# A change to a kernel

A Trainium2 kernel in Tile. Each change is traced through the code before it is run; then its result is given, and at the end why.

## The inputs

From the reference program:

~~~python
D_MODEL = 2048
BATCH = 1
SEQ = 256
DEPTH = 1
HEAD_DIM = 128
N_HEADS_MOBA = 8
N_HEADS_SB = 8
D_MOBA = N_HEADS_MOBA * HEAD_DIM
D_SB = N_HEADS_SB * HEAD_DIM
D_MIX = D_MOBA + D_SB
D_QKV = 3 * D_MIX
D_FF = 4 * D_MODEL
MOBA_BLOCK = 256
MOBA_TOPK = 3
MOBA_Q_CHUNK = 16
SB_Q_BLOCK = 128
ROPE_THETA = 500000.0
ROPE_DIMS = HEAD_DIM // 4
EPS = 1e-6
NEG = -1e30
kernel_name = "hymba_moba_stickbreaking_sqrelu_block"
_drawn_inputs = setup_inputs
def setup_inputs(seed: int = 0) -> dict:
    key = jax.random.key(seed)
    ks = jax.random.split(key, 12)
    f32 = jnp.float32
    x = jax.random.normal(ks[0], (BATCH, SEQ, D_MODEL), f32)
    mix_norm_g = 1.0 + 0.02 * jax.random.normal(ks[1], (DEPTH, D_MODEL), f32)
    w_in = jax.random.normal(ks[2], (DEPTH, D_MODEL, D_QKV), f32) * D_MODEL ** -0.5
    moba_out_g = 1.0 + 0.02 * jax.random.normal(ks[3], (DEPTH, D_MOBA), f32)
    sb_out_g = 1.0 + 0.02 * jax.random.normal(ks[4], (DEPTH, D_SB), f32)
    w_out = jax.random.normal(ks[5], (DEPTH, D_MIX, D_MODEL), f32) * D_MIX ** -0.5
    mlp_norm_g = 1.0 + 0.02 * jax.random.normal(ks[6], (DEPTH, D_MODEL), f32)
    w_up = jax.random.normal(ks[7], (DEPTH, D_MODEL, D_FF), f32) * D_MODEL ** -0.5
    w_down = jax.random.normal(ks[8], (DEPTH, D_FF, D_MODEL), f32) * D_FF ** -0.5
    final_norm_g = 1.0 + 0.02 * jax.random.normal(ks[9], (D_MODEL,), f32)
    return {"x": x, "mix_norm_g": mix_norm_g, "w_in": w_in, "moba_out_g": moba_out_g,
            "sb_out_g": sb_out_g, "w_out": w_out, "mlp_norm_g": mlp_norm_g,
            "w_up": w_up, "w_down": w_down, "final_norm_g": final_norm_g}
def setup_inputs(seed=0):
    import zlib
    import numpy as np
    out = dict(_drawn_inputs(seed))
    spreads = {}
    factors = {'moba_out_g': 5.659, 'sb_out_g': 5.394, 'mlp_norm_g': 3.699, 'final_norm_g': 2.786}
    for name, (base, spread) in spreads.items():
        noise = np.random.default_rng([zlib.crc32(name.encode()), seed]).standard_normal(out[name].shape)
        drawn = base * np.exp(spread * noise) if base else spread * noise
        out[name] = __import__('jax').numpy.asarray(drawn.astype(out[name].dtype))
    for name, factor in factors.items():
        out[name] = (out[name] * factor).astype(out[name].dtype)
    return out
~~~

## The kernel

This version passes the check below.

~~~python
from contextlib import ExitStack
import numpy as np
import concourse.bass as bass
import concourse.tile as tile
from concourse import mybir
from concourse._compat import with_exitstack
F32 = mybir.dt.float32
F32R = mybir.dt.float32r
AF = mybir.ActivationFunctionType
ALU = mybir.AluOpType
AX = mybir.AxisListType
P = 128
S = 256
D = 2048
DH = 128
NH = 8
DG = NH * DH
DQKV = 6 * DG
DFF = 4 * D
HALF = 16
THETA = 500000.0
EPS = 1e-6
NEG = -1e30
SCALE = DH ** -0.5
KI = 4
WARM0, WARM1 = 12, 6
CW = 512
def shape_constants():
    inv = (THETA ** (-np.arange(HALF, dtype=np.float32) / HALF)).astype(np.float32)
    ang = np.arange(S, dtype=np.float32)[None, :] * inv[:, None]
    c, s = np.cos(ang, dtype=np.float32), np.sin(ang, dtype=np.float32)
    out = np.zeros((P, 2 * S + 3 * P), np.float32)
    out[:2 * HALF, :S] = np.concatenate([c, c])
    out[:2 * HALF, S:2 * S] = np.concatenate([-s, s])
    diag = np.where(np.arange(P)[None, :] <= np.arange(P)[:, None], 0.0, NEG)
    out[:, 2 * S:2 * S + P] = diag
    out[:, 2 * S + 2 * P:] = diag
    return out
@with_exitstack
def layer(ctx: ExitStack, tc, x, mix_g, w_in, moba_g, sb_g, w_out, mlp_g, w_up, w_down, fin_g,
          consts, out):
    nc = tc.nc
    pool = lambda name, bufs=1, **k: ctx.enter_context(tc.tile_pool(name=name, bufs=bufs, **k))
    cp = pool("cp")
    rawp = pool("rawp", 3)
    hlp = pool("hlp", 3)
    acc = pool("acc", 6, space=bass.MemoryType.PSUM)
    att = pool("att", 2, space=bass.MemoryType.PSUM)
    ctx.enter_context(tc.manual_schedule())
    xs = cp.tile([P, 2, D], F32, name="xs")
    xv = x.rearrange("(t p) d -> p t d", p=P)
    grow = cp.tile([2 * HALF, P], F32, name="grow")
    gmix = cp.tile([HALF, P], F32, name="gmix")
    cst = cp.tile([P, 2 * S + 3 * P], F32, name="cst")
    cosr, sinr, dmask = cst[:32, :S], cst[:32, S:2 * S], cst[:, 2 * S:]
    def load_x(c):
        nc.sync.dma_start(xs[:, :, c * CW:(c + 1) * CW], xv[:, :, c * CW:(c + 1) * CW])
    ident = cp.tile([P, P], F32, name="ident")
    onesw = cp.tile([P, S], F32, name="onesw")
    nc.gpsimd.memset(onesw, 1.0)
    ones = onesw[:, :P]
    nc.gpsimd.affine_select(out=ident, in_=ones, pattern=[[-1, P]], compare_op=ALU.is_equal,
                            fill=0.0, base=0, channel_multiplier=1)
    mhalf = cp.tile([P, 2], F32, name="mhalf")
    nc.gpsimd.memset(mhalf, -0.5)
    items = []
    for h in range(2):
        for kind in ("q", "v", "k"):
            base = 3 * DG + {"q": 0, "k": 1, "v": 2}[kind] * DG + h * CW
            items += [("b" + kind, h, j, w_in, j * KI * P, base) for j in range(4)]
    for h in range(2):
        for kind in ("q", "v", "k"):
            base = {"q": 0, "k": 1, "v": 2}[kind] * DG + h * CW
            items += [("a" + kind, h, j, w_in, j * KI * P, base) for j in range(4)]
    for g in (1, 0):
        for c in (0, 2):
            items += [("o", (g, n), j, w_out, g * DG + j * KI * P, n * CW) for j in range(2) for n in (c, c + 1)]
    for hf in range(2):
        for c in range(8):
            items += [("u", (hf, c), j, w_up, j * KI * P, hf * 4096 + c * CW) for j in range(4)]
        for c in range(4):
            items += [("d", (hf, c), j, w_down, hf * 4096 + j * KI * P, c * CW) for j in range(8)]
    raws, parts = {}, {}
    def fetch(i):
        if i >= len(items):
            return
        _, _, _, w, k0, c0 = items[i]
        raw = rawp.tile([P, KI, CW], F32, name="raw")
        raws[i] = raw
        src = w[k0:k0 + KI * P, c0:c0 + CW].rearrange("(k p) c -> p k c", p=P)
        step = 1 if i == 0 else KI
        for k in range(0, KI, step):
            nc.sync.dma_start(raw[:, k:k + step], src[:, k:k + step])
    def split_hi(i, ks=slice(0, KI)):
        if i >= len(items):
            return
        if i not in parts:
            parts[i] = (hlp.tile([P, KI, CW], F32R, name="wh"), hlp.tile([P, KI, CW], F32R, name="wl"))
        nc.scalar.activation(parts[i][0][:, ks], raws[i][:, ks], AF.Copy)
    def split_lo(i, ks=slice(0, KI)):
        if i >= len(items):
            return
        wh, wl = parts[i]
        nc.vector.tensor_sub(wl[:, ks], raws[i][:, ks], wh[:, ks].bitcast(F32))
    def split_k(i, k, n=1):
        split_hi(i, slice(k, k + n))
        split_lo(i, slice(k, k + n))
    def rms_scale(r, ss, n):
        nc.vector.tensor_scalar(r, ss, 1.0 / n, EPS, op0=ALU.mult, op1=ALU.add)
        nc.gpsimd.tensor_tensor(r, r, mhalf[:, :r.shape[-1]], op=ALU.pow)
    junk = cp.tile([P, CW], F32, name="junk")
    g48 = cp.tile([P, 48], F32, name="g48")
    actT = cp.tile([P, 16, 2 * S], F32R, name="actT")
    def to_columns(src, gcol, kts, between=None):
        ps = [att.tile([P, 512], F32, name="att") for _ in range(2)]
        for n, k in enumerate(kts):
            for t in range(2):
                c = n // 2 * S + t * P
                nc.tensor.transpose(ps[n % 2][:, c:c + P], src[:, t, k * P:(k + 1) * P], ident)
        for n, k in enumerate(kts):
            g = g48[:, gcol + k:gcol + k + 1]
            src_ps = ps[n % 2][:, n // 2 * S:(n // 2 + 1) * S]
            hi, lo = actT[:, k, 0:S], actT[:, k, S:2 * S]
            nc.scalar.activation(hi, src_ps, AF.Copy, scale=g)
            nc.vector.scalar_tensor_tensor(lo, src_ps, g, hi.bitcast(F32), op0=ALU.mult, op1=ALU.subtract)
            if between:
                between(n)
    load_x(0)
    nc.scalar.dma_start(gmix, mix_g.rearrange("(k p) -> k p", p=P))
    for i in range(3):
        fetch(i)
        load_x(i + 1)
    ss1 = cp.tile([P, 2, 4], F32, name="ss1")
    r1 = cp.tile([P, 2], F32, name="r1")
    r1b = cp.tile([P, S], F32, name="r1b")
    def x_piece(c, n):
        def between(k):
            if k % 2:
                for j in range(k - 1, k + 1, n):
                    split_k(c, j, n)
        to_columns(xs, 0, list(range(4 * c, 4 * c + 4)), between)
    def x_square(c):
        for t in range(2):
            nc.scalar.activation(junk, xs[:, t, c * CW:(c + 1) * CW], AF.Square, accum_out=ss1[:, t, c:c + 1])
    def x_scale():
        nc.vector.tensor_reduce(r1, ss1, axis=AX.X, op=ALU.add)
        rms_scale(r1, r1, D)
        for t in range(2):
            nc.vector.tensor_scalar(junk[:, t * P:(t + 1) * P], ident, r1[:, t:t + 1], None, op0=ALU.mult)
    def x_spread():
        ps = att.tile([P, 512], F32, name="att")
        for t in range(2):
            nc.tensor.matmul(ps[:, t * P:(t + 1) * P], ones, junk[:, t * P:(t + 1) * P], start=True, stop=True)
        nc.scalar.copy(r1b, ps[:, :S])
    idle = acc.tile([P, 512], F32, name="acc")
    def warm(n):
        for _ in range(n):
            nc.tensor.transpose(idle[:, :P], ident, ident)
    nc.scalar.copy(junk[:, :1], mhalf[:, :1])
    warm(WARM0)
    gps = att.tile([P, 512], F32, name="att")
    nc.tensor.transpose(gps[:, :16], gmix, ident[:16, :16])
    nc.vector.tensor_copy(g48[:, :16], gps[:, :16])
    x_piece(0, 1)
    warm(WARM1)
    def small_operands():
        nc.scalar.dma_start(grow[0:16], mlp_g.rearrange("(k p) -> k p", p=P))
        nc.scalar.dma_start(grow[16:24], moba_g.rearrange("(k p) -> k p", p=P))
        nc.scalar.dma_start(grow[24:32], sb_g.rearrange("(k p) -> k p", p=P))
        nc.scalar.dma_start(cst, consts)
    def gains():
        ps = att.tile([P, 512], F32, name="att")
        nc.tensor.transpose(ps[:, :32], grow, ident[:32, :32])
        nc.vector.tensor_copy(g48[:, 16:48], ps[:, :32])
    def w_stationary(i, ps, j, nj, done):
        wh, wl = parts.pop(i)
        mk = [(m, k) for m in range(4) for k in range(KI)]
        if i < 3:
            mk = [(m, k) for k in range(KI) for m in range(4)]
        for n, (m, k) in enumerate(mk):
            kt = j * KI + k
            first, last = j == 0 and k == 0, j == nj - 1 and k == KI - 1
            nc.tensor.matmul(ps[m], wh[:, k, m * P:(m + 1) * P], actT[:, kt, :], start=first, stop=False)
            nc.tensor.matmul(ps[m][:, S:2 * S], wl[:, k, m * P:(m + 1) * P], actT[:, kt, 0:S],
                             start=False, stop=last)
            if last:
                done(m)
            if n == (3 if i < 3 else 7):
                yield
    def x_part(i, ps, j, nj, xT, k0, t, done):
        wh, wl = parts[i]
        for k in range(KI):
            kt = k0 + j * KI + k
            first, last = j == 0 and k == 0, j == nj - 1 and k == KI - 1
            hi, lo = xT[:, kt, t * P:(t + 1) * P], xT[:, kt, S + t * P:S + (t + 1) * P]
            nc.tensor.matmul(ps[t], hi, wh[:, k, :], start=first, stop=False)
            nc.tensor.matmul(ps[t], hi, wl[:, k, :], start=False, stop=False)
            nc.tensor.matmul(ps[t], lo, wh[:, k, :], start=False, stop=last)
        if last:
            done(t)
    def x_stationary(i, ps, j, nj, xT, k0, done):
        for t in range(2):
            x_part(i, ps, j, nj, xT, k0, t, done)
            if t == 0:
                yield
        parts.pop(i)
    LOOK = 2
    hooks = {}
    def at(slot, f, *a):
        hooks.setdefault(slot, []).append((f, a))
    def run_hooks(slot):
        for f, a in hooks.pop(slot, []):
            f(*a)
    state = {"i": 0}
    def step(work):
        i = state["i"]
        state["i"] += 1
        fetch(i + 3)
        h0, h1 = slice(0, KI // 2), slice(KI // 2, KI)
        ahead = i + LOOK if i >= LOOK else len(items)
        if i > LOOK:
            split_hi(ahead, h0)
        for _ in work(i):
            run_hooks(2 * i)
            split_hi(ahead, h1 if i > LOOK else slice(0, KI))
            split_lo(ahead, h0)
        run_hooks(2 * i + 1)
        split_lo(ahead, h1)
        del raws[i]
    for c in range(3):
        at(2 * c, x_piece, c + 1, 2)
    at(5, small_operands)
    for c in range(4):
        at((4, 5, 7, 9)[c], x_square, c)
    at(10, gains)
    at(10, x_scale)
    at(12, x_spread)
    with ExitStack() as phase:
        qkvp = phase.enter_context(tc.tile_pool(name="qkvp", bufs=2))
        aw = phase.enter_context(tc.tile_pool(name="aw", bufs=2))
        op = phase.enter_context(tc.tile_pool(name="op", bufs=1))
        oT = op.tile([P, 16, 2 * S], F32R, name="oT")
        osq = op.tile([P, S], F32, name="osq")
        rg = op.tile([P, 2, 2], F32, name="rg")
        def qk_out(dst, ps, m):
            low = aw.tile([P, S], F32, name="low")
            nc.scalar.copy(low, ps[:, S:2 * S])
            nc.vector.tensor_add(dst[:, m, :], ps[:, 0:S], low)
        def qk_scale(dst, m, rope):
            if rope:
                rot = aw.tile([32, 2, S], F32, name="rot", bufs=1)
                nc.vector.stream_shuffle(rot[:, 0], dst[:32, m, :], [(r + HALF) % 32 for r in range(32)])
                nc.vector.tensor_mul(rot[:, 0], rot[:, 0], sinr)
                nc.vector.tensor_mul(rot[:, 1], dst[:32, m, :], cosr)
                nc.vector.tensor_add(dst[:32, m, :], rot[:, 0], rot[:, 1])
            nc.gpsimd.tensor_mul(dst[:, m, :], dst[:, m, :], r1b)
        def scores(qT, kT, m):
            ps = att.tile([P, 512], F32, name="att")
            nc.tensor.matmul(ps[:, 0:P], qT[:, m, 0:P], kT[:, m, 0:P], start=True, stop=True)
            nc.tensor.matmul(ps[:, P:3 * P], qT[:, m, P:S], kT[:, m, :], start=True, stop=True)
            return ps
        def probs_sb(qT, kT, m, box):
            ps = scores(qT, kT, m)
            a = aw.tile([P, 3 * P], F32, name="prob", bufs=4)
            s = aw.tile([P, 3 * P], F32, name="stay")
            c = aw.tile([P, 3 * P], F32, name="cum")
            nc.scalar.activation(a, ps[:, :3 * P], AF.Sigmoid, scale=SCALE)
            nc.scalar.activation(s, ps[:, :3 * P], AF.Sigmoid, scale=-SCALE)
            for b in (0, 2):
                blk = slice(b * P, (b + 1) * P)
                nc.gpsimd.affine_select(out=a[:, blk], in_=a[:, blk], pattern=[[-1, P]], compare_op=ALU.is_gt,
                                        fill=0.0, base=0, channel_multiplier=1)
                nc.gpsimd.affine_select(out=s[:, blk], in_=s[:, blk], pattern=[[-1, P]], compare_op=ALU.is_gt,
                                        fill=1.0, base=0, channel_multiplier=1)
            for lo, hi in ((0, P), (P, 3 * P)):
                nc.vector.tensor_tensor_scan(c[:, lo:hi][:, ::-1], s[:, lo:hi][:, ::-1], onesw[:, :hi - lo], 1.0,
                                             op0=ALU.mult, op1=ALU.mult)
            n = 3 * P - 1
            nc.vector.tensor_mul(a[:, :n], a[:, :n], c[:, 1:])
            box[m] = a
        def probs_moba(qT, kT, m, box):
            ps = scores(qT, kT, m)
            a = aw.tile([P, 3 * P], F32, name="prob", bufs=4)
            st = aw.tile([P, 4], F32, name="st")
            nc.vector.scalar_tensor_tensor(a, ps[:, :3 * P], SCALE, dmask, op0=ALU.mult, op1=ALU.add)
            for t, (lo, hi) in enumerate(((0, P), (P, 3 * P))):
                nc.vector.tensor_reduce(st[:, t:t + 1], a[:, lo:hi], axis=AX.X, op=ALU.max, negate=True)
                nc.scalar.activation(a[:, lo:hi], a[:, lo:hi], AF.Exp, bias=st[:, t:t + 1],
                                     accum_out=st[:, 2 + t:3 + t])
            nc.vector.reciprocal(st[:, 2:4], st[:, 2:4])
            for t, (lo, hi) in enumerate(((0, P), (P, 3 * P))):
                nc.vector.tensor_scalar(a[:, lo:hi], a[:, lo:hi], st[:, 2 + t:3 + t], None, op0=ALU.mult)
            box[m] = a
        def turn(m, box, tbox):
            a = box.pop(m)
            ps = att.tile([P, 512], F32, name="att")
            for b in range(3):
                nc.tensor.transpose(ps[:, b * P:(b + 1) * P], a[:, b * P:(b + 1) * P], ident)
            aT = aw.tile([P, 3 * P], F32, name="aT")
            nc.scalar.copy(aT, ps[:, :3 * P])
            tbox[m] = aT
        def values(g, h, m, vs, tbox):
            aT = tbox.pop(m)
            e = g * NH + h * 4 + m
            col = slice(m * P, (m + 1) * P)
            ps = att.tile([P, 512], F32, name="att")
            nc.tensor.matmul(ps[:, :S], vs[:, 0, col], aT[:, :S], start=True, stop=False)
            nc.tensor.matmul(ps[:, P:S], vs[:, 1, col], aT[:, S:3 * P], start=False, stop=True)
            gain = g48[:, 32 + e:33 + e]
            hi, lo = oT[:, e, 0:S], oT[:, e, S:2 * S]
            fresh = h == 0 and m == 0
            sq = osq if fresh else aw.tile([P, S], F32, name="sq")
            nc.scalar.activation(hi, ps[:, :S], AF.Copy, scale=gain)
            nc.scalar.activation(sq, ps[:, :S], AF.Square)
            nc.vector.scalar_tensor_tensor(lo, ps[:, :S], gain, hi.bitcast(F32), op0=ALU.mult, op1=ALU.subtract)
            if not fresh:
                nc.gpsimd.tensor_add(osq, osq, sq)
        def group_scale(g):
            ps = att.tile([P, 512], F32, name="att")
            for t in range(2):
                nc.tensor.matmul(ps[:, t:t + 1], osq[:, t * P:(t + 1) * P], ones[:, 0:1], start=True, stop=True)
            nc.vector.tensor_copy(rg[:, g, :], ps[:, 0:2])
            rms_scale(rg[:, g, :], rg[:, g, :], DG)
        for gi, (g, h) in enumerate(((1, 0), (1, 1), (0, 0), (0, 1))):
            rope = g == 0
            gap, d1, d2 = (3, 4, 5) if gi == 3 else (4, 5, 7)
            qT = qkvp.tile([P, 4, S], F32, name="qT")
            kT = qkvp.tile([P, 4, S], F32, name="kT")
            vs = qkvp.tile([P, 2, CW], F32, name="vs")
            def v_out(t):
                if t == 0:
                    nc.scalar.activation(vs[:, 0, :], ps[0], AF.Copy, scale=r1[:, 0:1])
                else:
                    nc.vector.tensor_scalar(vs[:, 1, :], ps[1], r1[:, 1:2], None, op0=ALU.mult)
            def head_out(kind, m):
                dst = qT if kind == "q" else kT
                qk_out(dst, ps[m], m)
                if kind == "q":
                    at(2 * state["i"] + (6 if gi == 0 else 0) + 2 * m, qk_scale, dst, m, rope)
                elif m == 0:
                    qk_scale(dst, m, rope)
                else:
                    at(2 * state["i"] + gap * m - 1, qk_scale, dst, m, rope)
            for kind in "qvk":
                ps = [acc.tile([P, 512], F32, name="acc") for _ in range(2 if kind == "v" else 4)]
                for j in range(4):
                    if kind == "v":
                        step(lambda i: x_stationary(i, ps, j, 4, actT, 0, v_out))
                    else:
                        step(lambda i: w_stationary(i, ps, j, 4, lambda m: head_out(kind, m)))
            box, tbox = {}, {}
            i0 = 2 * state["i"]
            probs = probs_moba if g == 0 else probs_sb
            for m in range(4):
                at(i0 + 2 + gap * m, probs, qT, kT, m, box)
                at(i0 + 2 + gap * m + d1, turn, m, box, tbox)
                at(i0 + 2 + gap * m + d2, values, g, h, m, vs, tbox)
            if h == 1:
                at(i0 + 2 + gap * 3 + d2 + 2, group_scale, g)
        ssx = op.tile([P, 2, 4], F32, name="ssx")
        def o_out(g, c, ps, t):
            cs = slice(c * CW, (c + 1) * CW)
            nc.vector.scalar_tensor_tensor(xs[:, t, cs], ps[t], rg[:, g, t:t + 1], xs[:, t, cs],
                                           op0=ALU.mult, op1=ALU.add)
            if g == 0:
                nc.scalar.activation(junk[:, :CW], xs[:, t, cs], AF.Square, accum_out=ssx[:, t, c:c + 1])
        for g in (1, 0):
            for c in (0, 2):
                ps = [[acc.tile([P, 512], F32, name="acc") for _ in range(2)] for _ in range(2)]
                for j in range(2):
                    for n in range(2):
                        step(lambda i: x_stationary(i, ps[n], j, 2, oT, g * NH,
                                                    lambda t: o_out(g, c + n, ps[n], t)))
                        if g == 0 and j == 1:
                            at(2 * state["i"], to_columns, xs, 16, list(range(4 * (c + n), 4 * (c + n) + 4)))
        r2 = cp.tile([P, 2], F32, name="r2")
        nc.vector.tensor_reduce(r2, ssx, axis=AX.X, op=ALU.add)
        nc.vector.tensor_scalar(r2, r2, 1.0 / D, EPS, op0=ALU.mult, op1=ALU.add)
        nc.vector.reciprocal(r2, r2)
    mp = pool("mp")
    mw = pool("mw", 3)
    fgb = mp.tile([P, D], F32, name="fgb")
    def load_fgb():
        nc.scalar.dma_start(fgb, fin_g.rearrange("(o d) -> o d", o=1).to_broadcast([P, D]))
    at(2 * state["i"] + 16, load_fgb)
    uT = mp.tile([P, 32, 2 * S], F32R, name="uT")
    ssf = mp.tile([P, 2, 4], F32, name="ssf")
    rf = mp.tile([P, 2], F32, name="rf")
    def up_out(ps, f):
        low = mw.tile([P, S], F32, name="ulow")
        u = mw.tile([P, S], F32, name="u")
        hi, lo = uT[:, f, 0:S], uT[:, f, S:2 * S]
        nc.scalar.copy(low, ps[:, S:2 * S])
        nc.vector.tensor_add(u, ps[:, 0:S], low)
        nc.vector.scalar_tensor_tensor(u, u, 0.0, u, op0=ALU.max, op1=ALU.mult)
        nc.scalar.activation(hi, u, AF.Copy)
        nc.gpsimd.tensor_sub(lo, u, hi.bitcast(F32))
    def d_out(hf, c, ps, t):
        cs = slice(c * CW, (c + 1) * CW)
        nc.vector.scalar_tensor_tensor(xs[:, t, cs], ps[t], r2[:, t:t + 1], xs[:, t, cs],
                                       op0=ALU.mult, op1=ALU.add)
        if hf == 1:
            nc.scalar.activation(junk[:, :CW], xs[:, t, cs], AF.Square, accum_out=ssf[:, t, c:c + 1])
            if c < 3:
                nc.vector.tensor_mul(xs[:, t, cs], xs[:, t, cs], fgb[:, cs])
            if c == 2:
                nc.vector.tensor_reduce(rf[:, t:t + 1], ssf[:, t, :3], axis=AX.X, op=ALU.add)
                nc.vector.tensor_scalar(rf[:, t:t + 1], rf[:, t:t + 1], 1.0 / D, EPS, op0=ALU.mult, op1=ALU.add)
            if c == 3:
                finish(t)
    def finish(t):
        r = rf[:, t:t + 1]
        nc.vector.scalar_tensor_tensor(r, ssf[:, t, 3:4], 1.0 / D, r, op0=ALU.mult, op1=ALU.add)
        nc.gpsimd.tensor_tensor(r, r, mhalf[:, :1], op=ALU.pow)
        for c in range(4):
            cs = slice(c * CW, (c + 1) * CW)
            o = xs[:, t, cs]
            if c % 2:
                if c == 3:
                    nc.vector.scalar_tensor_tensor(o, o, r, fgb[:, cs], op0=ALU.mult, op1=ALU.mult)
                else:
                    nc.scalar.activation(o, o, AF.Copy, scale=r)
                nc.scalar.dma_start(out[t * P:(t + 1) * P, cs], o)
            else:
                nc.vector.tensor_scalar(o, o, r, None, op0=ALU.mult)
                nc.sync.dma_start(out[t * P:(t + 1) * P, cs], o)
    for hf in range(2):
        for c in range(8):
            ps = [acc.tile([P, 512], F32, name="acc") for _ in range(4)]
            for j in range(4):
                step(lambda i: w_stationary(i, ps, j, 4, lambda m: up_out(ps[m], c * 4 + m)))
        for c in range(4):
            ps = [acc.tile([P, 512], F32, name="acc") for _ in range(2)]
            tail = 2 if hf == 1 and c == 3 else 0
            for j in range(8 - tail):
                step(lambda i: x_stationary(i, ps, j, 8, uT, 0, lambda t: d_out(hf, c, ps, t)))
    for t in range(2):
        for j in range(8 - tail, 8):
            x_part(len(items) - 8 + j, ps, j, 8, uT, 0, t, lambda t: d_out(hf, c, ps, t))
_INS = ["x", "mix_norm_g", "w_in", "moba_out_g", "sb_out_g", "w_out", "mlp_norm_g", "w_up", "w_down",
        "final_norm_g"]
def kernel(**inputs):
    import concourse.bacc as _bacc
    from concourse.bass_utils import run_bass_kernel_spmd as _run
    nc = _bacc.Bacc("TRN2", target_bir_lowering=False, num_devices=1)
    arrays, args = {}, []
    for name in _INS:
        a = np.asarray(inputs[name])
        a = np.ascontiguousarray(a[0] if name != "final_norm_g" else a)
        arrays[f"in_{name}"] = a
    arrays["in_consts"] = shape_constants()
    for name, a in arrays.items():
        args.append(nc.dram_tensor(name, a.shape, mybir.dt.from_np(a.dtype), kind="ExternalInput").ap())
    o = nc.dram_tensor("out_0", (S, D), F32, kind="ExternalOutput").ap()
    with tile.TileContext(nc) as tc:
        layer(tc, *args, o)
    r = _run(nc, [arrays], core_ids=[0])
    return r.results[0]["out_0"].reshape(1, S, D)
~~~

## The check

Each version is built for the chip and then run in the instruction-level simulator with its race detector on. The run must end, and the outputs must be finite and agree with the reference within bounds. A version can fail by a data race, a semaphore race, a deadlock, NaN or inf, wrong values, a read of memory that it has not written, or a refusal by the build. The simulator fills memory that was never written with NaN and refuses most reads of bytes that still belong to an earlier tile. Tile gives a tile its slot at its first write; tiles of one tag take their slots in the order in which the code first writes them, while other ready work may be reordered; a deadlock over slots is found when the kernel is built. The race detector takes semaphore waits and drains, with what follows from them, as order. Queue order serves between TensorE's matmuls and transposes, except in the row-tile case below; on another engine it does not order a compute instruction's write after an earlier compute instruction's read, whatever the distance. It also counts as data races, when nothing orders them, two engines on one PSUM bank and 32-partition quadrant, reads included; two matmuls from different row tiles of one tiling mode into one bank and quadrant; and two Pool instructions in which different Q7 cores both read or both write the same 16 partitions, the cores being counted from each operand's start partition. A wait on an engine's compute instruction covers its earlier compute instructions. Most reads of SBUF or PSUM bytes last written under another tensor's name are refused, padding included.

## Change 1, to the kernel above

~~~diff
--- before.py
+++ after.py
@@ -53,8 +53,11 @@
     gmix = cp.tile([HALF, P], F32, name="gmix")
     cst = cp.tile([P, 2 * S + 3 * P], F32, name="cst")
     cosr, sinr, dmask = cst[:32, :S], cst[:32, S:2 * S], cst[:, 2 * S:]
-    def load_x(c):
-        nc.sync.dma_start(xs[:, :, c * CW:(c + 1) * CW], xv[:, :, c * CW:(c + 1) * CW])
+    def load_x(c0, c1, queue=None):
+        (queue or nc.sync).dma_start(xs[:, :, c0:c1], xv[:, :, c0:c1])
+    load_x(0, CW // 2)
+    nc.scalar.dma_start(gmix, mix_g.rearrange("(k p) -> k p", p=P))
+    load_x(CW // 2, CW, nc.scalar)
     ident = cp.tile([P, P], F32, name="ident")
     onesw = cp.tile([P, S], F32, name="onesw")
     nc.gpsimd.memset(onesw, 1.0)
@@ -125,11 +128,9 @@
             nc.vector.scalar_tensor_tensor(lo, src_ps, g, hi.bitcast(F32), op0=ALU.mult, op1=ALU.subtract)
             if between:
                 between(n)
-    load_x(0)
-    nc.scalar.dma_start(gmix, mix_g.rearrange("(k p) -> k p", p=P))
     for i in range(3):
         fetch(i)
-        load_x(i + 1)
+        load_x((i + 1) * CW, (i + 2) * CW)
     ss1 = cp.tile([P, 2, 4], F32, name="ss1")
     r1 = cp.tile([P, 2], F32, name="r1")
     r1b = cp.tile([P, S], F32, name="r1b")
@@ -139,6 +140,8 @@
                 for j in range(k - 1, k + 1, n):
                     split_k(c, j, n)
         to_columns(xs, 0, list(range(4 * c, 4 * c + 4)), between)
+    def x_first(k0):
+        to_columns(xs, 0, [k0, k0 + 1], lambda n: split_k(0, k0 + n))
     def x_square(c):
         for t in range(2):
             nc.scalar.activation(junk, xs[:, t, c * CW:(c + 1) * CW], AF.Square, accum_out=ss1[:, t, c:c + 1])
@@ -161,7 +164,7 @@
     gps = att.tile([P, 512], F32, name="att")
     nc.tensor.transpose(gps[:, :16], gmix, ident[:16, :16])
     nc.vector.tensor_copy(g48[:, :16], gps[:, :16])
-    x_piece(0, 1)
+    x_first(0)
     warm(WARM1)
     def small_operands():
         nc.scalar.dma_start(grow[0:16], mlp_g.rearrange("(k p) -> k p", p=P))
@@ -185,17 +188,17 @@
                              start=False, stop=last)
             if last:
                 done(m)
-            if n == (3 if i < 3 else 7):
+            if n == (3 if i < 3 else 7) or (i == 0 and n == 7):
                 yield
-    def x_part(i, ps, j, nj, xT, k0, t, done):
+    def x_part(i, ps, j, nj, xT, k0, t, done, cols=slice(0, CW)):
         wh, wl = parts[i]
         for k in range(KI):
             kt = k0 + j * KI + k
             first, last = j == 0 and k == 0, j == nj - 1 and k == KI - 1
             hi, lo = xT[:, kt, t * P:(t + 1) * P], xT[:, kt, S + t * P:S + (t + 1) * P]
-            nc.tensor.matmul(ps[t], hi, wh[:, k, :], start=first, stop=False)
-            nc.tensor.matmul(ps[t], hi, wl[:, k, :], start=False, stop=False)
-            nc.tensor.matmul(ps[t], lo, wh[:, k, :], start=False, stop=last)
+            nc.tensor.matmul(ps[t][:, cols], hi, wh[:, k, cols], start=first, stop=False)
+            nc.tensor.matmul(ps[t][:, cols], hi, wl[:, k, cols], start=False, stop=False)
+            nc.tensor.matmul(ps[t][:, cols], lo, wh[:, k, cols], start=False, stop=last)
         if last:
             done(t)
     def x_stationary(i, ps, j, nj, xT, k0, done):
@@ -220,14 +223,16 @@
         ahead = i + LOOK if i >= LOOK else len(items)
         if i > LOOK:
             split_hi(ahead, h0)
-        for _ in work(i):
-            run_hooks(2 * i)
+        for part, _ in enumerate(work(i)):
+            run_hooks((i, part) if part else 2 * i)
             split_hi(ahead, h1 if i > LOOK else slice(0, KI))
             split_lo(ahead, h0)
         run_hooks(2 * i + 1)
         split_lo(ahead, h1)
         del raws[i]
-    for c in range(3):
+    at(0, x_first, 2)
+    at((0, 1), x_piece, 1, 2)
+    for c in range(1, 3):
         at(2 * c, x_piece, c + 1, 2)
     at(5, small_operands)
     for c in range(4):
@@ -384,7 +389,7 @@
         nc.scalar.dma_start(fgb, fin_g.rearrange("(o d) -> o d", o=1).to_broadcast([P, D]))
     at(2 * state["i"] + 16, load_fgb)
     uT = mp.tile([P, 32, 2 * S], F32R, name="uT")
-    ssf = mp.tile([P, 2, 4], F32, name="ssf")
+    ssf = mp.tile([P, 2, 5], F32, name="ssf")
     rf = mp.tile([P, 2], F32, name="rf")
     def up_out(ps, f):
         low = mw.tile([P, S], F32, name="ulow")
@@ -395,35 +400,38 @@
         nc.vector.scalar_tensor_tensor(u, u, 0.0, u, op0=ALU.max, op1=ALU.mult)
         nc.scalar.activation(hi, u, AF.Copy)
         nc.gpsimd.tensor_sub(lo, u, hi.bitcast(F32))
+    def d_add(ps, t, c0, c1):
+        nc.vector.scalar_tensor_tensor(xs[:, t, c0:c1], ps[t][:, c0 % CW:c0 % CW + c1 - c0], r2[:, t:t + 1],
+                                       xs[:, t, c0:c1], op0=ALU.mult, op1=ALU.add)
+    def d_square(t, c0, c1, n):
+        nc.scalar.activation(junk[:, :c1 - c0], xs[:, t, c0:c1], AF.Square, scale=float(D) ** -0.5,
+                             accum_out=ssf[:, t, n:n + 1])
+    def d_gain(t, c0, c1):
+        nc.vector.tensor_mul(xs[:, t, c0:c1], xs[:, t, c0:c1], fgb[:, c0:c1])
     def d_out(hf, c, ps, t):
-        cs = slice(c * CW, (c + 1) * CW)
-        nc.vector.scalar_tensor_tensor(xs[:, t, cs], ps[t], r2[:, t:t + 1], xs[:, t, cs],
-                                       op0=ALU.mult, op1=ALU.add)
+        c0, c1 = c * CW, (c + 1) * CW
+        d_add(ps, t, c0, c1)
         if hf == 1:
-            nc.scalar.activation(junk[:, :CW], xs[:, t, cs], AF.Square, accum_out=ssf[:, t, c:c + 1])
+            d_square(t, c0, c1, c)
             if c < 3:
-                nc.vector.tensor_mul(xs[:, t, cs], xs[:, t, cs], fgb[:, cs])
+                d_gain(t, c0, c1)
             if c == 2:
                 nc.vector.tensor_reduce(rf[:, t:t + 1], ssf[:, t, :3], axis=AX.X, op=ALU.add)
-                nc.vector.tensor_scalar(rf[:, t:t + 1], rf[:, t:t + 1], 1.0 / D, EPS, op0=ALU.mult, op1=ALU.add)
-            if c == 3:
-                finish(t)
-    def finish(t):
+                nc.vector.tensor_scalar(rf[:, t:t + 1], rf[:, t:t + 1], EPS, None, op0=ALU.add)
+    def finish(t, n, edge):
         r = rf[:, t:t + 1]
-        nc.vector.scalar_tensor_tensor(r, ssf[:, t, 3:4], 1.0 / D, r, op0=ALU.mult, op1=ALU.add)
-        nc.gpsimd.tensor_tensor(r, r, mhalf[:, :1], op=ALU.pow)
-        for c in range(4):
-            cs = slice(c * CW, (c + 1) * CW)
-            o = xs[:, t, cs]
-            if c % 2:
-                if c == 3:
-                    nc.vector.scalar_tensor_tensor(o, o, r, fgb[:, cs], op0=ALU.mult, op1=ALU.mult)
-                else:
-                    nc.scalar.activation(o, o, AF.Copy, scale=r)
-                nc.scalar.dma_start(out[t * P:(t + 1) * P, cs], o)
+        nc.gpsimd.tensor_scalar(r, ssf[:, t, n:n + 1], r, -0.5, op0=ALU.add, op1=ALU.pow)
+        halfway = 3 * CW + CW // 2
+        for c0, c1, by in ((0, CW, "v"), (CW, 2 * CW, "s"), (halfway, D, "v"), (2 * CW, 3 * CW, "v"),
+                           (3 * CW, halfway, "s")):
+            o = xs[:, t, c0:c1]
+            if by == "s" and c0 < edge:
+                nc.scalar.activation(o, o, AF.Copy, scale=r)
+            elif c0 < edge:
+                nc.vector.tensor_scalar(o, o, r, None, op0=ALU.mult)
             else:
-                nc.vector.tensor_scalar(o, o, r, None, op0=ALU.mult)
-                nc.sync.dma_start(out[t * P:(t + 1) * P, cs], o)
+                nc.vector.scalar_tensor_tensor(o, o, r, fgb[:, c0:c1], op0=ALU.mult, op1=ALU.mult)
+            (nc.scalar if by == "s" else nc.sync).dma_start(out[t * P:(t + 1) * P, c0:c1], o)
     for hf in range(2):
         for c in range(8):
             ps = [acc.tile([P, 512], F32, name="acc") for _ in range(4)]
@@ -434,9 +442,19 @@
             tail = 2 if hf == 1 and c == 3 else 0
             for j in range(8 - tail):
                 step(lambda i: x_stationary(i, ps, j, 8, uT, 0, lambda t: d_out(hf, c, ps, t)))
-    for t in range(2):
+    for j in range(8 - tail, 8):
+        x_part(len(items) - 8 + j, ps, j, 8, uT, 0, 0, lambda t: d_out(hf, c, ps, t))
+    finish(0, 3, 3 * CW)
+    for h in range(2):
+        c0, c1 = 3 * CW + h * CW // 2, 3 * CW + (h + 1) * CW // 2
         for j in range(8 - tail, 8):
-            x_part(len(items) - 8 + j, ps, j, 8, uT, 0, t, lambda t: d_out(hf, c, ps, t))
+            x_part(len(items) - 8 + j, ps, j, 8, uT, 0, 1, lambda t: d_add(ps, t, c0, c1),
+                   slice(c0 % CW, c0 % CW + CW // 2))
+        d_square(1, c0, c1, 3 + h)
+        if h == 0:
+            d_gain(1, c0, c1)
+            nc.vector.tensor_add(rf[:, 1:2], rf[:, 1:2], ssf[:, 1, 3:4])
+    finish(1, 4, 3 * CW + CW // 2)
 _INS = ["x", "mix_norm_g", "w_in", "moba_out_g", "sb_out_g", "w_out", "mlp_norm_g", "w_up", "w_down",
         "final_norm_g"]
 def kernel(**inputs):
~~~

### Trace

1. The diff in order.
   - `load_x` takes columns and a queue. xs chunk 0 now arrives in two halves, on sync and scalar, with the gmix load between them.
   - The later chunks use `load_x((i + 1) * CW, (i + 2) * CW)`.
   - `x_first(k0)` is new: it turns two k-tiles through two att tiles into actT and calls `split_k(0, k0 + n)` on the hlp tags wh and wl.
   - `x_first(0)` replaces `x_piece(0, 1)`.
   - `w_stationary` yields a second time for item 0, at n == 7.
   - `x_part` takes `cols`.
   - `step` enumerates the yields, and later yields use the hook key (i, part).
   - The hooks become 0: `x_first(2)`, (0, 1): `x_piece(1, 2)`, 2 and 4: `x_piece` of chunks 2 and 3.
   - ssf grows to [P, 2, 5]. `d_add`, `d_square` and `d_gain` are factored out.
   - `finish` uses one Pool `tensor_scalar` and five output ranges. The tail of t=1 runs in column halves.

2. Loads. The first halves cover columns 0:256 and 256:512. The loop gives 512:1024, 1024:1536 and 1536:2048. Together these fill all 2048 columns of xs. `x_first(0)` transposes columns 0:256, which the first load writes; `x_first(2)` transposes 256:512, which the scalar load writes. Both are DMAs into one tile, with disjoint ranges, and Tile makes the readers wait. gmix is written before its transpose. This closes.

3. att use in `x_first`. For kts [0, 1], n=0 goes to ps[0] and n=1 to ps[1], each at c = 0 and 128, which is 256 fp32 columns in one bank. `src_ps` reads `[:, 0:256]` of each. The evacuations write actT k=0,1 (later 2,3), in both the hi and lo halves. gps was read by `tensor_copy` before its slot returns. The two att slots suffice, because each call ends with both tiles read.

4. Hook keys. For item 0, `mk` has k outermost, so n=3 ends k=0 and n=7 ends k=1. At the first yield part is 0, so `(i, part) if part else 2 * i` gives 0 and `x_first(2)` runs. At the second yield the key is (0, 1) and `x_piece(1, 2)` runs. Other items yield once, so they use 2*i. The moving operands for item 0 therefore exist in time: actT k=0,1 before the step, k=2,3 at the first yield, ahead of n=8. Item 0's `ahead` is len(items), so the other split calls return. What of the stationary operand for k=2,3?

5. Before step 0, `x_first(0)` calls `split_k(0, 0)` and `split_k(0, 1)`. The first reaches `if i not in parts: parts[i] = (hlp.tile(...), hlp.tile(...))` and makes a pair, here A. Both write only `[:, 0]` and `[:, 1]` of A's wh and wl. Nothing else touches A before the step.

6. Step 0 starts the generator, whose first line is unchanged: `wh, wl = parts.pop(i)`. The locals wh and wl are pair A, and key 0 is gone from `parts`. Matmuls n=0..3 use `wh[:, 0, ...]`, then the yield.

7. Hook 0 then runs `x_first(2)`, whose `between` calls `split_k(0, 2)`. In `split_hi`, i = 0 < len(items), and 0 is not in `parts`, so a second pair B is made. `nc.scalar.activation(parts[i][0][:, ks], raws[i][:, ks], AF.Copy)` writes B k=2; `split_lo` fetches pair B and writes its wl. `split_k(0, 3)` fills B k=3. raws[0] still exists, because `del raws[i]` comes at the end of the step, so no Python error stops this.

8. Could the generator pick up B afterwards? It resumes with its locals, which are still A, and no line fetches `parts[0]` again. Matmuls n=4..7 read A k=1, written. n=8 is m=0, k=2: `nc.tensor.matmul(ps[m], wh[:, k, m * P:(m + 1) * P], actT[:, kt, :], ...)` reads A `wh[:, 2, 0:128]`. n=8..15 read k=2 and n=12..15 read k=3, in wl too. No line writes those bytes of A. The parent called `x_piece(0, 1)` wholly before the pop, so all four k were filled; item c+1's splits in step c also precede its own pop.

9. Does anything earlier occupy A's slots? A is the first wh and the first wl tile of hlp, and cp, rawp and hlp are open from the start, so those bytes have never been written at all. The simulator's fill there is NaN.

10. hlp has three: A, B, item 1's pair, then item 2's pair needs a slot that A or B has freed, A's after step 0's last matmuls, B's after its splits, while it is first written at hook 2 in step 1. B has no matmul as reader and is released after its splits. No cycle arises, and `parts[0]` staying in the dictionary is harmless since no later line asks for it.

11. Tail, t=0. The j=6,7 parts add to ps[0], then `d_out` squares chunk 3 into ssf column 3. `scale=D ** -0.5` under Square gives x²/D; rf holds the three sums plus EPS. Pool adds rf and raises to -0.5: SBUF operands only, so Pool's lack of a PSUM path is not touched. With edge 1536, both halves of chunk 3 take fgb in the last op and chunks 0..2 already had it.

12. Tail, t=1. `first` is false for j=6,7, so neither half clears the bank bits; cols 0:256 and 256:512 match ps, wh and wl. `d_add` of half 0 reads the bank that half 1's matmuls write next, and Tile's same-bank tracking orders the pair. ssf columns 3 and 4 are both written before use. With edge 1792, 1536:1792 got `d_gain` and 1792:2048 takes fgb last. The five ranges cover 0:2048 once. This closes.

13. Forecast. The tail and the loads hold. The certain fault, on every schedule, is met at item 0's ninth stationary load: k=2 of pair A is read although its split went into pair B. The read of never-written memory comes before any NaN it would carry into ps, so an unwritten read is expected as the first failure, with NaN as its neighbouring form.

Verdict before the run: it reads memory that it has not written, or goes out of bounds (chance of passing: 2 in 100).

### Result

The version was refused by the build.

~~~text
AssertionError: tensor_scalar on nc.gpsimd: op0=add and op1=pow must each be one of bypass, add, subtract, mult, max, min, is_equal, is_gt, is_ge, is_le, is_lt, the Pool engine's TENSOR_SCALAR op set (neuron-cc: NCC_IXCG966 "Instruction engine check failed (Pool)"; a bit-vector op pair is a Vector-engine-only form there, NCC_IBIR766). not_equal and the bit-vector ops run on nc.vector.tensor_scalar; divide, pow, mod and abs_max on neither engine's tensor_scalar
  line 474, in kernel: layer(tc, *args, o)
  line 447, in layer: finish(0, 3, 3 * CW)
  line 423, in finish: nc.gpsimd.tensor_scalar(r, ssf[:, t, n:n + 1], r, -0.5, op0=ALU.add, op1=ALU.pow)
~~~

## Trying a fix

The build refuses `nc.gpsimd.tensor_scalar` in `finish`, first reached by `finish(0, 3, 3 * CW)`, because op1=pow is outside the Pool TENSOR_SCALAR set; op0=add is inside it. Change 1 merged the parent's add and its `tensor_tensor` pow into this line. Trace step 11 checked only that the operands lie in SBUF. The message bars pow from the Vector form too, so the repair here supplies the sum and then the parent's Pool `tensor_tensor` with `mhalf`, which `rms_scale` also uses. A Pool `tensor_add` keeps both on Pool. No other printed `tensor_scalar` uses pow. Steps 5 to 8 hold as well: `parts.pop(i)` precedes hook 0, so k=2 and k=3 fill a second pair. Item 0's entry must outlive its yields, so the pop moves behind the loop, as `x_stationary` has it.

~~~diff
--- before.py
+++ after.py
@@ -177,5 +177,5 @@
         nc.vector.tensor_copy(g48[:, 16:48], ps[:, :32])
     def w_stationary(i, ps, j, nj, done):
-        wh, wl = parts.pop(i)
+        wh, wl = parts[i]
         mk = [(m, k) for m in range(4) for k in range(KI)]
         if i < 3:
@@ -191,4 +191,5 @@
             if n == (3 if i < 3 else 7) or (i == 0 and n == 7):
                 yield
+        parts.pop(i)
     def x_part(i, ps, j, nj, xT, k0, t, done, cols=slice(0, CW)):
         wh, wl = parts[i]
@@ -421,5 +422,6 @@
     def finish(t, n, edge):
         r = rf[:, t:t + 1]
-        nc.gpsimd.tensor_scalar(r, ssf[:, t, n:n + 1], r, -0.5, op0=ALU.add, op1=ALU.pow)
+        nc.gpsimd.tensor_add(r, r, ssf[:, t, n:n + 1])
+        nc.gpsimd.tensor_tensor(r, r, mhalf[:, :1], op=ALU.pow)
         halfway = 3 * CW + CW // 2
         for c0, c1, by in ((0, CW, "v"), (CW, 2 * CW, "s"), (halfway, D, "v"), (2 * CW, 3 * CW, "v"),
~~~

Both Pool forms already stand in the passing kernel, and both start at partition 0, so their cores agree. With the entry kept, `split_k(0, 2)` and `split_k(0, 3)` fill the pair that n=8 to 15 read; the three wh and wl slots serve items 0 to 2 and then turn over. The sums in rf and ssf stay complete. The remaining risk is a fault in the column-halved tail that the refusal hid, which seems small because the accumulation bits and ranges were recounted. Chance of passing: 88 in 100.

The patched version stopped with an error in the simulator.

~~~text
RuntimeError: I-8608: start=False matmul into acc_8351 outside an open accumulation group in that PSUM bank (none started, already stopped, or the data belongs to another group): missing start=True?
~~~

### A second try, on top of the first

The first faults are gone: the build accepts both Pool lines and the run passes the pair fault. A fault in the tail, which they hid, now shows. The message names a start=False matmul into an acc bank with no open group. The t=1 group opens at j=0, k=0 and is open through j=5. In `for h in range(2)`, h=0 reaches j=7, k=3, where `last` gives stop=True over columns 0:256. That closes the bank's group, not half of it. The first h=1 matmul, j=6, k=0, has start=False because `first` needs j == 0. Change 1's column halves set this off; step 12 missed it. Half 1 must own a group. Deferring the stop would make `d_add` read an open group, so half 1 gets a fresh acc tile instead, and half 0's `d_add` takes all 512 columns of ps[1].

~~~diff
--- before.py
+++ after.py
@@ -450,6 +450,7 @@
     for h in range(2):
         c0, c1 = 3 * CW + h * CW // 2, 3 * CW + (h + 1) * CW // 2
+        dst, j0 = (ps, 0) if h == 0 else ([None, acc.tile([P, 512], F32, name="acc")], 8 - tail)
         for j in range(8 - tail, 8):
-            x_part(len(items) - 8 + j, ps, j, 8, uT, 0, 1, lambda t: d_add(ps, t, c0, c1),
+            x_part(len(items) - 8 + j, dst, j - j0, 8 - j0, uT, j0 * KI, 1, lambda t: d_add(dst, t, c0, D),
                    slice(c0 % CW, c0 % CW + CW // 2))
         d_square(1, c0, c1, 3 + h)
~~~

Half 1 now calls `x_part` with j 0 and 1 of 2 and k0 24, so kt is still 24 to 31, and its first matmul has start=True. Columns 1792:2048 receive the j=0..5 sum from ps[1] and then the j=6,7 sum, both times r2, before `d_square`. An acc slot is free, since older tiles were read before. The split addition changes only rounding. What remains is a race or bound nearby that has not yet been met. Chance of passing: 90 in 100.

The patched version passed the check.

The pass confirms that the build accepts the Pool pair and that the new acc group meets the accumulation rule; the patched version was not run on a chip. The moved `parts.pop(i)` and the `h` loop were not tested alone. "Half 1 must own a group" is too strong, since no run deferred the stop. The patch cures the faults for the check, keeps the column halves, and costs an extra acc tile and a wider `d_add`.

## Why change 1 failed

The first fault is an operation outside the set that the build's message allows for Pool `tensor_scalar`. Before the change the exponent came from `mhalf` in a Pool `tensor_tensor`, a form that the check accepts.

The second rule comes from the simulator. For these matmuls, as the message puts it, `start=False` needs an accumulation group still open in the PSUM bank, and here `stop=True` over some columns ended the group for the bank. Before the change the j=7, k=3 product of t=1 stopped the group once, over all 512 columns, and no matmul followed it there. The column halves put a stop in the middle.

Here only the checker objects. The Trainium skill's page "PSUM — Partial Sum Buffer" gives `last_mm` no observable effect and says that the bits stay set until the next `first_mm`, so a chip would have added half 1's products to the sum. The fresh tile with its own start cures the fault for the check.

On a chip. The build refuses this version, so no program exists and nothing reaches a chip.

The trace in hindsight. Step 11 went wrong. It reached the deciding line and said "Pool adds rf and raises to -0.5: SBUF operands only", checking the memory of the operands but not whether this instruction takes `pow`. The printed code gave a warning: the passing kernel raises to a power only in a Pool `tensor_tensor` with `mhalf`. The exact set of permitted operations comes only from the message.

Step 12 went wrong too. It checked that `first` is false for j=6,7, so that the bits survive, but not that `last` becomes true at the end of half 0 as well as of half 1. Its "This closes" holds for the bits and the ranges, not for the check's account of groups.

Steps 5 to 7 describe a real third fault by the printed code. Its failure as an unwritten read was not run. The patched version removes it, with `wh, wl = parts[i]` at the start and `parts.pop(i)` after the loop.

Step 13 ranked that fault first, but a refusal by the build comes before any read in the simulator. Its "The tail and the loads hold" is false for the tail, which holds both the refused line and the early stop. Its "ninth stationary load" is also miscounted: n=8 is the ninth (m, k) entry, with two matmuls each, so its first matmul is the seventeenth. Step 8 misstates a range: with k outermost, n=8..11 read k=2 and n=12..15 read k=3, not n=8..15 for k=2. The first try's "Steps 5 to 8 hold as well" is too broad by that range; the pair fault itself stands.

To carry over. When a change fuses a Pool `tensor_tensor` power into `tensor_scalar`, check each of op0 and op1 against that instruction's own permitted set, as well as the operands' memory. When it splits an accumulation by columns, follow the stop flag as well as the start flag through each part. Rank a build refusal ahead of any fault that only a run would meet.
